# A change to a kernel

A Trainium2 kernel in Tile. Each change is traced through the code before it is run; then its result is given, and at the end why.

## The inputs

From the reference program:

~~~python
D_MODEL = 1024
BATCH = 1
SEQ = 512
DEPTH = 1
N_MEM = 256
EPS = 1e-6
GLA_HEADS = 4
GLA_DK = D_MODEL // (2 * GLA_HEADS)
GLA_DV = D_MODEL // GLA_HEADS
GLA_RANK = 16
GLA_GATE_NORM = 16.0
GLA_CHUNK = 64
DSA_HEADS = 8
DSA_KV_HEADS = 2
DSA_HD = D_MODEL // DSA_HEADS
IDX_HEADS = 8
IDX_DIM = 64
TOPK_MAX = 256
Q_BLOCK = 128
REL_BUCKETS = 32
REL_MAX_DIST = 128
X_HEADS = 4
X_HD = D_MODEL // X_HEADS
N_BRANCH = 3
SPLIT_SIZES = (
    GLA_HEADS * GLA_DK,
    GLA_HEADS * GLA_DK,
    GLA_HEADS * GLA_DV,
    GLA_RANK,
    GLA_HEADS * GLA_DV,
    DSA_HEADS * DSA_HD,
    DSA_KV_HEADS * DSA_HD,
    DSA_KV_HEADS * DSA_HD,
    IDX_HEADS * IDX_DIM,
    IDX_DIM,
    IDX_HEADS,
    DSA_HEADS * DSA_HD,
    X_HEADS * X_HD,
    X_HEADS * X_HD,
    N_BRANCH * D_MODEL,
)
W_IN_COLS = 11352
kernel_name = "hybrid_gla_dsa_memxattn_gated_merge"
_drawn_inputs = setup_inputs
def setup_inputs(seed: int = 0) -> dict:
    key = jax.random.key(seed)
    ks = jax.random.split(key, 16)
    D = D_MODEL
    def w(k, shape, fan_in):
        return jax.random.normal(k, shape, jnp.float32) * (fan_in ** -0.5)
    def gain(k, shape):
        return 1.0 + 0.05 * jax.random.normal(k, shape, jnp.float32)
    return {
        "x": jax.random.normal(ks[0], (BATCH, SEQ, D), jnp.float32),
        "mem": jax.random.normal(ks[1], (BATCH, N_MEM, D), jnp.float32),
        "g_pre": gain(ks[2], (DEPTH, D)),
        "g_post": gain(ks[3], (DEPTH, D)),
        "g_mem": gain(ks[4], (DEPTH, D)),
        "w_in": w(ks[5], (DEPTH, D, W_IN_COLS), D),
        "w_gla_a_up": w(ks[6], (DEPTH, GLA_RANK, GLA_HEADS * GLA_DK), GLA_RANK),
        "b_gla_a": 0.1 * jax.random.normal(ks[7], (DEPTH, GLA_HEADS * GLA_DK), jnp.float32),
        "g_gla": gain(ks[8], (DEPTH, GLA_DV)),
        "rel_bias": 0.5 * jax.random.normal(ks[9], (REL_BUCKETS, DSA_HEADS), jnp.float32),
        "w_mem_kv": w(ks[10], (DEPTH, D, 2 * X_HEADS * X_HD), D),
        "w_gla_out": w(ks[11], (DEPTH, GLA_HEADS * GLA_DV, D), GLA_HEADS * GLA_DV),
        "w_dsa_out": w(ks[12], (DEPTH, DSA_HEADS * DSA_HD, D), DSA_HEADS * DSA_HD),
        "w_x_out": w(ks[13], (DEPTH, X_HEADS * X_HD, D), X_HEADS * X_HD),
        "w_o": w(ks[14], (DEPTH, D, D), D),
    }
def setup_inputs(seed=0):
    import zlib
    import numpy as np
    out = dict(_drawn_inputs(seed))
    spreads = {}
    factors = {'g_mem': 8.0, 'w_gla_a_up': 5.002, 'b_gla_a': 8.0, 'g_gla': 8.0, 'rel_bias': 6.899}
    for name, (base, spread) in spreads.items():
        noise = np.random.default_rng([zlib.crc32(name.encode()), seed]).standard_normal(out[name].shape)
        drawn = base * np.exp(spread * noise) if base else spread * noise
        out[name] = __import__('jax').numpy.asarray(drawn.astype(out[name].dtype))
    for name, factor in factors.items():
        out[name] = (out[name] * factor).astype(out[name].dtype)
    return out
~~~

## The kernel

This version passes the check below. Parts that the changes do not touch are left out, as marked.

~~~python
import math
from contextlib import ExitStack
import numpy as np
import concourse.bass as bass
import concourse.tile as tile
from concourse import mybir
from concourse._compat import with_exitstack
F32 = mybir.dt.float32
F32R = mybir.dt.float32r
U8 = mybir.dt.uint8
AF = mybir.ActivationFunctionType
OP = mybir.AluOpType
AX = mybir.AxisListType
D = 1024
T = 512
M = 256
KT = 8
EPS = 1e-6
FMAX = 3.4028234663852886e38
FILL = -3.0e38
OFF = {}
_o = 0
# ... lines 23 to 27 left out
PAIRS = []
def _pair(name, a, b):
    PAIRS.append((name, a, b))
# ... lines 31 to 42 left out
NORMAL = ("gv", "dv")
PIDX = {n: i for i, (n, _, _) in enumerate(PAIRS)}
@with_exitstack
def trunk(ctx, tc, x, x_t, mem, w_in, w_c, w_kv, w_out, w_o, cols, g_mem, g_post, w_up, rel, onehot, out):
    nc = tc.nc
    pe, act, dve, pool, sp = nc.tensor, nc.scalar, nc.vector, nc.gpsimd, nc.sync
    const = ctx.enter_context(tc.tile_pool(name="const", bufs=1))
    keep = ctx.enter_context(tc.tile_pool(name="keep", bufs=1))
    wp = ctx.enter_context(tc.tile_pool(name="wp", bufs=1))
    wk = ctx.enter_context(tc.tile_pool(name="wk", bufs=1))
    sm = ctx.enter_context(tc.tile_pool(name="sm", bufs=24))
    ps = ctx.enter_context(tc.tile_pool(name="ps", bufs=1, space=bass.MemoryType.PSUM))
    dr = ctx.enter_context(tc.tile_pool(name="dr", bufs=1, space=bass.MemoryType.DRAM))
    NW2 = 19
    PSB = {"mm": 2, "at": 3, "tp": 2, "ac": 1}
    def psum(tag, name):
        return ps.tile([128, 512], F32, name=name, tag=tag, bufs=PSB[tag])
    def s8(name, n):
        return sm.tile([128, n], F32, name=name, tag="sm", padded_shape=[128, 8])
    def w2(name, dt=F32, n=512):
        return wk.tile([128, n], dt, name=name, tag="w2", bufs=NW2)
    def w4(name, dt=F32, n=1024):
        return wk.tile([128, n], dt, name=name, tag="w4", bufs=4)
    def k2(tag, name, dt=F32, n=512):
        return keep.tile([128, n], dt, name=name, tag=tag, bufs=8)
    def kv4(name, shape, dt):
        return keep.tile([128] + shape, dt, name=name, tag="kva", bufs=4)
    def f(ap):
        return ap.bitcast(F32)
    def high(hi, src, scale=1.0):
        act.activation(hi, src, AF.Copy, scale=scale)
    def low(lo, src, hi, scale=1.0):
        if isinstance(scale, float) and scale == 1.0:
            dve.tensor_tensor(lo, src, f(hi), op=OP.subtract)
        else:
            dve.scalar_tensor_tensor(lo, src, scale, f(hi), op0=OP.mult, op1=OP.subtract)
    def split(hi, lo, src, scale=1.0):
        high(hi, src, scale)
        low(lo, src, hi, scale)
    def mm3(o, lh, ll, rh, rl, first=True, last=True):
        pe.matmul(o, lh, rh, start=first, stop=False)
        pe.matmul(o, lh, rl, start=False, stop=False)
        pe.matmul(o, ll, rh, start=False, stop=last)
    chunks, loads = [], []
    def add_chunks(src, normal, n=2):
        loads.append([src, n, None])
        for i in range(n):
            chunks.append([len(loads) - 1, i, normal, None])
    state = {"load": 0, "split": 0}
    def load_next(parts=1):
        if state["load"] == len(loads):
            return
        e = loads[state["load"]]
        state["load"] += 1
        src, n, _ = e
        e[2] = wp.tile([128, n, 1024], F32, name="wraw", tag="wraw", bufs=2)
        for i in range(parts):
            c = slice(i * n // parts, (i + 1) * n // parts)
            sp.dma_start(e[2][:, c], src[:, c])
    def chunk_shape(normal):
        if normal is None:
            return [128, 2, 512], "p (k m) -> p k m", dict(m=512)
        if normal:
            return [128, 2, 4, 128], "p (c k m) -> p c k m", dict(c=2, m=128)
        return [128, KT, 128], "p (k m) -> p k m", dict(m=128)
    def split_next(dst=None):
        c = state["split"]
        state["split"] += 1
        li, i, normal, _ = chunks[c]
        shape, pat, kw = chunk_shape(normal)
        if dst is None:
            dst = [wp.tile(shape, F32R, name=n, tag=n, bufs=4) for n in ("whi", "wlo")]
        src = loads[li][2][:, i].rearrange(pat, **kw)
        high(dst[0], src)
        late.append((low, (dst[1], src, dst[0])))
        chunks[c][3] = dst
        if i == loads[li][1] - 1:
            load_next()
    late = []
    def flush():
        while late:
            fn, a = late.pop(0)
            fn(*a)
    def need(c, now=False):
        while state["split"] <= min(c, len(chunks) - 1):
            split_next()
        if now:
            flush()
    units, slots = [], {}
    where = {}
    def unit(name, quarter, done):
        where[name] = len(units)
        units.append((quarter, done))
    def at(name, s, fn, *a):
        slots.setdefault(4 * where[name] + s, []).append((fn, a))
    def unit_t(name, rhs, done, n=T):
        c = len(units)
        o = []
        def quarter(q):
            if q == 0:
                o.append(psum("mm", name))
            wh, wl = chunks[c][3]
            for k in (2 * q, 2 * q + 1):
                rh, rl = rhs(k)
                mm3(o[0][:, :n], wh[:, k], wl[:, k], rh, rl, k == 0, k == KT - 1)
        unit(name, quarter, lambda: done(o[0]))
    def unit_n(name, first, lhs, tiles, done):
        o = []
        def quarter(q):
            if q == 0:
                o.append(psum("mm", name))
            n = len(tiles)
            for i in range(2 * n * q, 2 * n * q + 2 * n):
                j, k = divmod(i, KT)
                wh, wl = chunks[first + k // 4][3]
                ah, al = lhs(k, tiles[j])
                mm3(o[0][:, 256 * j:256 * j + 256], ah, al, wh[:, :, k % 4], wl[:, :, k % 4],
                    k == 0, k == KT - 1)
        unit(name, quarter, lambda: done(o[0]))
    hh = keep.tile([128, KT, T], F32R, name="hh", tag="hh")
    hl = keep.tile([128, KT, T], F32R, name="hl", tag="hl")
    def h_rhs(k):
        return hh[:, k], hl[:, k]
    def h_lhs(k, tt):
        t = slice(128 * tt, 128 * tt + 128)
        return hh[:, k, t], hl[:, k, t]
    gh, gl = [], []
    def g_rhs(k):
        return gh[k], gl[k]
    def g_lhs(k, tt):
        t = slice(128 * tt, 128 * tt + 128)
        return gh[k][:, t], gl[k][:, t]
    def win_t(name, done, **kw):
        add_chunks(w_in[PIDX[name]], False)
        for i in range(2):
            unit_t(f"{name}.{i}", kw.get("rhs", h_rhs), lambda p, i=i: done(i, p), kw.get("n", T))
    def win_n(name, done, lhs=h_lhs):
        add_chunks(w_in[PIDX[name]], True)
        first = len(units)
        for i in range(2):
            unit_n(f"{name}.{i}", first, lhs, (2 * i, 2 * i + 1), lambda p, i=i: done(i, p))
    ident = const.tile([128, 128], F32)
    pool.memset(ident, 1.0)
    pool.affine_select(ident, ident, pattern=[[1, 128]], compare_op=OP.is_equal, fill=0.0,
                       base=0, channel_multiplier=-1)
    mhalf = const.tile([128, 8], F32)
    pool.memset(mhalf, -0.5)
    zeros = w2("zeros", F32R)
    dve.memset(f(zeros), 0.0)
    rmask = k2("yl", "rmask")
    pool.memset(rmask, 1.0)
    pool.memset(rmask.rearrange("p (c s) -> p c s", s=64)[:, :, 0:1], 0.0)
    uph = k2("yl", "uph", F32R)
    pool.memset(f(uph), 0.0)
    ar = k2("yl", "ar", F32R)
    pool.memset(f(ar), 0.0)
    cmask_f = w2("cmask_f", n=128)
    pool.memset(cmask_f, 1.0)
    pool.affine_select(cmask_f, cmask_f, pattern=[[1, 128]], compare_op=OP.is_ge, fill=0.0,
                       base=0, channel_multiplier=-1)
    cmask = const.tile([128, 128], U8)
    attz = const.tile([128, 4, 128], F32)
    pool.memset(attz, 0.0)
    maskadd = [const.tile([128, 128 * (b + 1)], F32, name=f"madd{b}") for b in range(4)]
    pool.memset(maskadd[0], 0.0)
    pool.affine_select(maskadd[0], maskadd[0], pattern=[[-1, 128]], compare_op=OP.is_ge,
                       fill=-1e30, base=0, channel_multiplier=1)
    col = const.tile([128, 14], F32)
    ba, ggla, gpre = col[:, 0:4], col[:, 4:6], col[:, 6:14]
    def rstd_of(v, n):
        r = s8("rstd", n)
        pool.tensor_tensor(r, v, mhalf[:, :n], op=OP.pow)
        return r
    def norm_sq(xt, xn):
        ss = s8("ss", 2)
        for i in range(2):
            act.activation(xn[i], xt[i], AF.Square, scale=1.0 / 32, accum_out=ss[:, i:i + 1])
        return ss
    def norm_scale(xt, xn, ss, g):
        v = s8("var", 1)
        dve.scalar_tensor_tensor(v, ss[:, 0:1], EPS, ss[:, 1:2], op0=OP.add, op1=OP.add)
        r = rstd_of(v, 1)
        for i in range(2):
            dve.scalar_tensor_tensor(xn[i], xt[i], r[:, 0:1], g[i], op0=OP.mult, op1=OP.mult)
    def norm_turn(xn, dst, tags=("tp", "tp")):
        pts = []
        for i in range(2):
            p = psum(tags[i], "xps")
            for j in range(4):
                pe.transpose(p[:, 128 * j:128 * j + 128], xn[i][:, 128 * j:128 * j + 128], ident)
            pts.append(p.rearrange("p (k t) -> p k t", k=4))
            high(dst(i)[0], pts[i])
        return lambda: [low(dst(i)[1], pts[i], dst(i)[0]) for i in range(2)]
    R = {}
    def dv_done(tt, p):
        split(R["dvh"][:, tt], R["dvl"][:, tt], p[:, :256], R["rstd"][:, tt:tt + 1])
    win_n("dv", None)
    def dv_half(half, po):
        wh, wl = chunks[half][3]
        for p, ks in ((0, (0, 1)), (0, (2, 3)), (1, (0, 1, 2, 3)), (2, (0, 1, 2, 3))):
            for k in ks:
                for tt in range(4):
                    ah, al = g_lhs(4 * half + k, tt)
                    pe.matmul(po[tt][:, :256], al if p == 1 else ah, (wl if p == 2 else wh)[:, :, k],
                              start=half + p + k == 0, stop=(half, p, k) == (1, 2, 3))
    def rstd_row():
        p = psum("tp", "rps")
        for tt in range(4):
            pe.matmul(p[:, 128 * tt:128 * tt + 128], R["rstd"][:, tt:tt + 1].to_broadcast([128, 128]),
                      ident, start=True, stop=True)
        R["row"] = w2("row")
        act.activation(R["row"], p, AF.Copy)
    def h_norm(k):
        xt = R["xt"][k // 2][:, k % 2]
        dve.scalar_tensor_tensor(xt, xt, gpre[:, k:k + 1], R["row"], op0=OP.mult, op1=OP.mult)
        split(hh[:, k], hl[:, k], xt)
    def pc_done(o):
        p = w2("pc")
        dve.tensor_tensor(p, o, R["row"], op=OP.mult)
        ikh, ikl = k2("yl", "ikh", F32R), k2("yl", "ikl", F32R)
        alow = k2("yl", "alow")
        high(ar[64:80], p[64:80])
        act.activation(alow[64:128], p[64:128], AF.Copy)
        high(ikh[0:64], p[0:64])
        low(ikl[0:64], p[0:64], ikh[0:64])
        sp.dma_start(f(ar[32:48]), f(ar[64:80]))
        sp.dma_start(f(ikh[64:128]), f(ikh[0:64]))
        sp.dma_start(f(ikl[64:128]), f(ikl[0:64]))
        R.update(ikh=ikh, ikl=ikl, alow=alow)
    def gate_operands():
        alow, up = R["alow"], R["upraw"]
        t = w2("at_", F32R)
        high(t[96:112], alow[96:112])
        low(ar[96:112], alow[96:112], t[96:112])
        high(uph[64:80], up[64:80])
        high(uph[96:112], up[96:112])
        high(t[32:48], up[32:48])
        low(uph[32:48], up[32:48], t[32:48])
    iw = const.tile([128, 4, 8], F32)
    def turn_iw():
        p = psum("tp", "iwps")
        for tt in range(4):
            pe.transpose(p[:, 64 * tt:64 * tt + 64],
                         R["alow"][64:128, 128 * tt:128 * tt + 128], ident[64:128, 64:128])
        act.activation(iw, p[:, 0:256].rearrange("p (t c) -> p t c", t=4)[:, :, 16:24], AF.Copy,
                       scale=(8.0 ** -0.5) * (64.0 ** -0.5))
    add_chunks(w_c, False, 1)
    unit_t("pc", g_rhs, pc_done)
    GV = {}
    def gv_done(h, i, p):
        if i == 0:
            GV[h] = [w4(n, F32R).rearrange("p (t d) -> p t d", t=4) for n in ("vh", "vl")]
        vh, vl = GV[h]
        if h == 0:
            for j in range(2):
                tt = 2 * i + j
                split(vh[:, tt], vl[:, tt], p[:, 256 * j:256 * j + 256], R["rstd"][:, tt:tt + 1])
            return
        split(vh[:, 2 * i:2 * i + 2], vl[:, 2 * i:2 * i + 2], p.rearrange("p (t d) -> p t d", t=2))
    win_n("gv0", lambda i, p: gv_done(0, i, p), g_lhs)
    def gate_log(h):
        if h == 0:
            R["e"] = [kv4("ebig", [2, 512], F32) for _ in range(2)]
            R["m"] = []
        p = psum("at", "pla")
        pe.matmul(p, uph[:, 128 * h:128 * h + 128], ar, start=True, stop=True)
        e = R["e"][h // 2][:, h % 2]
        act.activation(e, p, AF.Abs, bias=ba[:, h:h + 1])
        m = w2("la_m")
        dve.tensor_scalar(m, p, ba[:, h:h + 1], 0.0, op0=OP.add, op1=OP.min)
        act.activation(e, e, AF.Exp, scale=-1.0)
        R["m"].append(m)
    cum = []
    def gate_ln(i):
        act.activation(R["e"][i], R["e"][i], AF.Ln, bias=1.0)
    def gate_sum(h):
        m = R["m"][h]
        dve.tensor_tensor(m, m, R["e"][h // 2][:, h % 2], op=OP.subtract)
        c = k2("yh", f"cum{h}")
        dve.tensor_tensor_scan(c, rmask, m, 0.0, op0=OP.mult, op1=OP.add)
        cum.append(c)
    for k in range(8):
        at(("pc", "gv0.0")[k // 4], k % 4, h_norm, k)
    at("gv0.0", 0, gate_operands)
    at("gv0.0", 2, turn_iw)
    for h in range(4):
        at("gv0.1", h, gate_log, h)
    iqs = []
    def iq_done(i, p):
        ev, od = k2("acc", "iqe", F32R, 384), k2("acc", "iqo", F32R, 384)
        high(ev[0:64], p[0:64, :384])
        high(od[64:128], p[64:128, :384])
        l = w2("iql", F32R, 384)
        low(l[0:64], p[0:64, :384], ev[0:64])
        low(l[64:128], p[64:128, :384], od[64:128])
        sp.dma_start(f(ev[64:128]), f(l[0:64]))
        sp.dma_start(f(od[0:64]), f(l[64:128]))
        iqs.extend([ev, od])
    for i in range(2):
        win_t(f"iq{i}", iq_done, n=384, rhs=lambda k: (hh[:, k, 128:512], hl[:, k, 128:512]))
    at("iq0.0", 2, gate_ln, 0)
    at("iq0.0", 3, gate_ln, 1)
    def score(b, h):
        n = 128 * (b + 1)
        sc = maskadd[b]
        qsl = slice(128 * (b - 1), 128 * b)
        p = psum("at", "pis")
        pe.matmul(p[:, :n], iqs[h][:, qsl], R["ikh"][:, :n], start=True, stop=False)
        pe.matmul(p[:, :n], iqs[h][:, qsl], R["ikl"][:, :n], start=False, stop=True)
        r = w2("relu")
        act.activation(r[:, :n], p[:, :n], AF.Relu)
        if h == 0:
            dve.tensor_scalar(sc, r[:, :n], iw[:, b, 0:1], None, op0=OP.mult)
        else:
            dve.scalar_tensor_tensor(sc, r[:, :n], iw[:, b, h:h + 1], sc, op0=OP.mult, op1=OP.add)
        if h == 7:
            pool.affine_select(sc[:, 128 * b:n], sc[:, 128 * b:n], pattern=[[-1, 128]],
                               compare_op=OP.is_ge, fill=FILL, base=0, channel_multiplier=1)
    M8 = {}
    def topk_max():
        for b in range(1, 4):
            M8[b] = s8("m8", 8)
            dve.max(out=M8[b], in_=maskadd[b])
    def topk_drop():
        for b in range(1, 4):
            dve.match_replace(out=maskadd[b], in_to_replace=M8[b], in_values=maskadd[b],
                              imm_value=-FMAX)
    def topk_mask():
        for sc in maskadd[1:]:
            dve.tensor_scalar(sc, sc, -FMAX, -1e30, op0=OP.not_equal, op1=OP.mult)
    SKEW = 128 * 641
    bs = dr.tile([8, 640], F32, name="bs")
    bd = dr.tile([8, SKEW], F32, name="bd")
    def bias_load():
        R["oh"] = w4("oh", n=640)
        sp.dma_start(R["oh"][0:32], onehot)
    def bias_rows():
        brow = w4("brow", n=640)
        for c0, c1 in ((0, 512), (512, 640)):
            p = psum("at", "prel")
            pe.matmul(p[0:8, :c1 - c0], R["relt"], R["oh"][0:32, c0:c1], start=True, stop=True)
            act.activation(brow[0:8, c0:c1], p[0:8, :c1 - c0], AF.Copy)
        sp.dma_start(bs, brow[0:8, 0:640])
    def bias_spread():
        sp.dma_start(bd.rearrange("h (p m) -> h p m", m=641)[:, :, 0:640],
                     bs[:, None, :].to_broadcast([8, 128, 640]))
    acc = [None] * 8
    yh = [None] * 8
    yl = [None] * 8
    zs = {}
    def y_split(i, y):
        yh[i], yl[i] = k2("yh", f"yh{i}", F32R), k2("yl", f"yl{i}", F32R)
        split(yh[i], yl[i], y)
    def z_done(name, i, p):
        th = w2("th")
        act.activation(th, p, AF.Tanh, scale=0.5)
        dve.scalar_tensor_tensor(th, th, 1.0, p, op0=OP.add, op1=OP.mult)
        zs[name, i] = th
    def z_units(name):
        win_t(name, lambda i, p: z_done(name, i, p))
    gth = {}
    def gate_done(b, j, p):
        th = w2("gth")
        act.activation(th, p, AF.Tanh, scale=0.5)
        gth[b, j] = th
    def gate_units(b, jp):
        win_t(f"gate{b}{jp}", lambda i, p: gate_done(b, 2 * jp + i, p))
    def out_done(b, j, p):
        th = gth[b, j]
        if b == 0:
            acc[j] = k2("acc", f"acc{j}")
            dve.scalar_tensor_tensor(acc[j], th, 1.0, p, op0=OP.add, op1=OP.mult)
        else:
            dve.scalar_tensor_tensor(th, th, 1.0, p, op0=OP.add, op1=OP.mult)
            dve.tensor_tensor(acc[j], acc[j], th, op=OP.add)
    def out_units(b, jp):
        add_chunks(w_out[4 * b + jp], False)
        for i in range(2):
            j = 2 * jp + i
            unit_t(f"out{b}{j}", lambda k: (yh[k], yl[k]), lambda p, j=j: out_done(b, j, p))
    def c8(ap):
        return ap.rearrange("p (c s) -> p c s", s=64)
    G = [dict() for _ in range(4)]
    def gla_pair(h, name, n):
        if h:
            return [k2("acc", name + e, F32R, n) for e in "hl"]
        if name == "q2":
            return [w2(name + e, F32R, n) for e in "hl"]
        t = kv4(name, [2, 512], F32R)
        return t[:, 0, :n], t[:, 1, :n]
    def gla_exps(h):
        g, c = G[h], cum[h]
        eb, enb, et = w2("eb"), w2("enb"), w2("et")
        dve.tensor_tensor(c8(et), c8(c)[:, :, 63:64].to_broadcast([128, 8, 64]), c8(c),
                          op=OP.subtract)
        act.activation(eb, c, AF.Exp, scale=1.0 / 16)
        act.activation(enb, c, AF.Exp, scale=-1.0 / 16)
        act.activation(et, et, AF.Exp, scale=1.0 / 16)
        dec = c8(eb)[:, :, 63]
        pd = s8("pd", 4)
        dve.tensor_tensor(pd, dec[:, 0:8:2], dec[:, 1:8:2], op=OP.mult)
        g.update(eb=eb, enb=enb, et=et, pd=pd)
    def gla_q(h, p):
        g = G[h]
        eb = g["eb"]
        qd = w2("qd")
        dve.scalar_tensor_tensor(qd, p, 128.0 ** -0.5, eb, op0=OP.mult, op1=OP.mult)
        q2 = w2("q2", n=384)
        act.activation(c8(q2)[:, 0:6:2], c8(qd)[:, 2:8:2], AF.Copy)
        dve.tensor_tensor(c8(q2)[:, 1:6:2], c8(qd)[:, 3:8:2],
                          c8(eb)[:, 2:8:2, 63:64].to_broadcast([128, 3, 64]), op=OP.mult)
        q2h, q2l = gla_pair(h, "q2", 384)
        split(q2h, q2l, q2)
        g.update(qd=qd, q2h=q2h, q2l=q2l)
    def gla_k(h, p):
        g = G[h]
        kd, kte, kk = w2("kd"), w2("kte", n=256), w2("kk", n=384)
        et, eb = g["et"], g["eb"]
        dve.tensor_tensor(kd, p, g["enb"], op=OP.mult)
        dve.tensor_tensor(c8(kte), c8(p)[:, 0:8:2], c8(et)[:, 0:8:2], op=OP.mult)
        kk3 = kk.rearrange("p (c s) -> p c s", s=128)
        dve.tensor_tensor(kk3[:, :, 64:128], c8(p)[:, 1:6:2], c8(et)[:, 1:6:2], op=OP.mult)
        dve.tensor_tensor(kk3[:, :, 0:64], c8(kte)[:, 0:3],
                          c8(eb)[:, 1:6:2, 63:64].to_broadcast([128, 3, 64]), op=OP.mult)
        g.update(kd=kd, kte=kte, kk=kk)
    def gla_att(h, half):
        g = G[h]
        if half == 0:
            g["pa"] = psum("at", "pa")
        pa, qd = g["pa"], g["qd"]
        for p in (2 * half, 2 * half + 1):
            s = slice(128 * p, 128 * p + 128)
            pe.matmul(pa[:, s], g["kd"][:, s], qd[:, s], start=True, stop=True,
                      skip_group_check=True)
            pe.matmul(pa[0:64, 128 * p + 64:128 * p + 128], g["kte"][:, 64 * p:64 * p + 64],
                      qd[:, 128 * p + 64:128 * p + 128], start=True, stop=True,
                      skip_group_check=True)
        if half:
            dve.copy_predicated(attz, cmask[:, None, :].to_broadcast([128, 4, 128]),
                                pa.rearrange("p (a b) -> p a b", b=128))
            ah, al = [t.rearrange("p (a b) -> p a b", b=128) for t in gla_pair(h, "a", 512)]
            split(ah, al, attz)
            g.update(ah=ah, al=al)
    def gla_turn_k(h):
        g = G[h]
        tk = psum("tp", "tk")
        for p in range(3):
            pe.transpose(tk[:, 128 * p:128 * p + 128], g["kk"][:, 128 * p:128 * p + 128], ident)
        kkh, kkl = gla_pair(h, "kk", 384)
        split(kkh, kkl, tk[:, :384])
        g.update(kkh=kkh, kkl=kkl, S=[None])
    def gla_state(h, p):
# ... lines 495 to 499 left out
        S = w2("S", n=256)
# ... lines 501 to 514 left out
        on = g["on"]
        po = psum("at", "po")
# ... lines 517 to 535 left out
    def gla_y(h, i):
        to = psum("tp", "to")
        on = G[h]["on"]
        for p in range(4):
            pe.transpose(to[:, 128 * p:128 * p + 128],
                         on[:, 256 * p + 128 * i:256 * p + 128 * i + 128], ident)
        y = zs[f"gz{h}", i]
        dve.scalar_tensor_tensor(y, to, ggla[:, i:i + 1], y, op0=OP.mult, op1=OP.mult)
        y_split(2 * h + i, y)
# ... lines 545 to 550 left out
    Q = [dict() for _ in range(4)]
    def dk_done(i, p):
        if i == 0:
            R["kh"], R["kl"] = kv4("kh", [2, 512], F32R), kv4("kl", [2, 512], F32R)
        split(R["kh"][:, i], R["kl"][:, i], p)
    def dq_done(hp, i, p):
        qh, ql = w2("dqh", F32R), w2("dql", F32R)
        split(qh, ql, p, 128.0 ** -0.5)
        Q[hp][i] = qh, ql
    def dsa_start(hp):
        q = Q[hp]
        q["toe"] = [w2("toe") for _ in range(2)]
        for i in range(2):
            sp.dma_start(q["toe"][i], bass.AP(tensor=bd.tensor,
                                              offset=bd.offset + (2 * hp + i) * SKEW + 127,
                                              ap=[[640, 128], [1, 512]]))
        q["y"] = [w2("ydsa") for _ in range(2)]
    def dsa_bias(hp, c):
        qb, i = divmod(c, 2)
        n = 128 * (qb + 1)
        bm = w2("bm")
        pool.tensor_tensor(bm[:, :n], Q[hp]["toe"][i][:, 384 - 128 * qb:512], maskadd[qb], op=OP.add)
        Q[hp]["bm", c] = bm
# ... lines 574 to 603 left out
    def dsa_low(hp, c):
        qb, i = divmod(c, 2)
        q = Q[hp]
        pth, ptl = q["pt", qb]
        low(ptl[:, :qb + 1, i], q["tp", c], pth[:, :qb + 1, i])
    def dsa_norm(hp, c):
        n = 128 * (c // 2 + 1)
        bm = Q[hp]["bm", c]
        rc = s8("rc", 1)
        dve.reciprocal(rc, Q[hp]["su", c])
        dve.tensor_scalar(bm[:, :n], bm[:, :n], rc[:, 0:1], None, op0=OP.mult)
# ... lines 615 to 620 left out
        po = psum("ac", "pov")
# ... lines 622 to 628 left out
    def dsa_end(hp, i):
        y_split(2 * hp + i, Q[hp]["y"][i])
    def dsa_schedule(hp, name, step):
        def put(s, fn, *a):
            at(name, s, fn, hp, *a)
        put(-3, dsa_start)
        for c in range(8):
            put(4 + step * c, dsa_norm, c)
        for c in range(8):
            s = 2 + step * c
            put(max(s - 2, 1), dsa_bias, c)
            put(s, dsa_probs, c)
            put(s + 5, dsa_turn, c)
            put(s + 7, dsa_low, c)
            if c % 2:
                put(s + 9, dsa_out, c // 2)
# ... lines 645 to 654 left out
    def mem_load():
        gm = w4("gm")
        sp.dma_start(gm, bass.AP(tensor=g_mem.tensor, offset=g_mem.offset, ap=[[0, 128], [1, D]]))
        R["gm"] = gm
        R["mt"] = []
        for tt in range(2):
            mt = w4("mt")
            sp.dma_start(mt, mem[128 * tt:128 * tt + 128])
            R["mt"].append(mt)
        for i in range(2):
            mh.append(kv4(f"mh{i}", [4, 256], F32R))
            ml.append(kv4(f"ml{i}", [4, 256], F32R))
    def mem_sq(tt):
        xt = [R["mt"][tt][:, 512 * i:512 * i + 512] for i in range(2)]
        xn = [w2("xn") for _ in range(2)]
        R["mx", tt] = xt, xn, norm_sq(xt, xn)
    def mem_scale(tt):
        xt, xn, ss = R["mx", tt]
        norm_scale(xt, xn, ss, [R["gm"][:, 512 * i:512 * i + 512] for i in range(2)])
    def mem_turn(tt):
        t = slice(128 * tt, 128 * tt + 128)
        norm_turn(R["mx", tt][1], lambda i: (mh[i][:, :, t], ml[i][:, :, t]))()
    X = [dict() for _ in range(4)]
    def xq_done(h, i, p):
        qh, ql = w2("xqh", F32R), w2("xql", F32R)
        split(qh, ql, p, 1.0 / 16)
        X[h][i] = qh, ql
    def mk_done(h, i, p):
        if i == 0:
            X[h]["mk"] = w2("mkh", F32R), w2("mkl", F32R)
        a, b = X[h]["mk"]
        split(a[:, 256 * i:256 * i + 256], b[:, 256 * i:256 * i + 256], p[:, :256])
    def mv_done(h, i, p):
        if i == 0:
            X[h]["mv"] = w2("mvh", F32R), w2("mvl", F32R)
        a, b = X[h]["mv"]
        split(a[:, 256 * i:256 * i + 256], b[:, 256 * i:256 * i + 256], p[:, :256])
    def m_rhs(k):
        return mh[k // 4][:, k % 4], ml[k // 4][:, k % 4]
    def m_lhs(k, i):
        s = slice(128 * i, 128 * i + 128)
        return mh[k // 4][:, k % 4, s], ml[k // 4][:, k % 4, s]
    def xq_units(h):
        win_t(f"xq{h}", lambda i, p: xq_done(h, i, p))
    def mkv_units(h):
        add_chunks(w_kv[h], False)
        for i in range(2):
            unit_t(f"mk{h}.{i}", m_rhs, lambda p, i=i: mk_done(h, i, p), M)
        add_chunks(w_kv[4 + h], True)
        first = len(units)
        for i in range(2):
            unit_n(f"mv{h}.{i}", first, m_lhs, (i,), lambda p, i=i: mv_done(h, i, p))
    def x_logits(h, i, j):
        c = X[h]
        if j == 0:
            c["lg", i] = psum("at", "xlg")
        lg = c["lg", i]
        mkh, mkl = c["mk"]
# ... lines 713 to 716 left out
        if j:
            nm = s8("xnm", 2)
            dve.tensor_reduce(nm, lg.rearrange("p (t m) -> p t m", t=2), axis=AX.X, op=OP.max,
                              negate=True)
            e, su = w2("xe"), s8("xsu", 2)
            for j in range(2):
# ... lines 723 to 725 left out
    def x_norm(h, i):
        e, su = X[h]["e", i]
        rc = s8("xrc", 2)
        dve.reciprocal(rc, su)
        for j in range(2):
            dve.tensor_scalar(e[:, 256 * j:256 * j + 256], e[:, 256 * j:256 * j + 256],
                              rc[:, j:j + 1], None, op0=OP.mult)
    def x_turn(h, i):
        c = X[h]
        e = c["e", i][0]
        if i == 0:
            c["pt"] = [w4(n, F32R).rearrange("p (m t) -> p m t", m=2) for n in ("xpth", "xptl")]
        pth, ptl = c["pt"]
        tp = psum("tp", "xtp")
        for m in range(2):
            for j in range(2):
                pe.transpose(tp[:, 256 * m + 128 * j:256 * m + 128 * j + 128],
                             e[:, 256 * j + 128 * m:256 * j + 128 * m + 128], ident)
        t = slice(256 * i, 256 * i + 256)
        split(pth[:, :, t], ptl[:, :, t], tp.rearrange("p (m t) -> p m t", m=2))
    def x_out(h, i):
        c = X[h]
        pth, ptl = c["pt"]
        mvh, mvl = c["mv"]
        po = psum("ac", "xpo")
        for m in range(2):
            vsl = slice(256 * m + 128 * i, 256 * m + 128 * i + 128)
            mm3(po, mvh[:, vsl], mvl[:, vsl], pth[:, m], ptl[:, m], m == 0, m == 1)
        y = zs[f"xz{h}", i]
        dve.tensor_tensor(y, po, y, op=OP.mult)
        y_split(2 * h + i, y)
    xq_units(0)
# ... lines 758 to 773 left out
    out_units(2, 3)
    mg = [None] * 8
    def merged(j):
        mg[j] = w2(f"mgh{j}", F32R), w2(f"mgl{j}", F32R)
        split(mg[j][0], mg[j][1], acc[j], 0.25)
    F = {}
    def fin_load():
        F["g"] = [w2("gp") for _ in range(2)]
        for i in range(2):
            sp.dma_start(F["g"][i], bass.AP(tensor=g_post.tensor, offset=g_post.offset + 512 * i,
                                            ap=[[0, 128], [1, 512]]))
        F["x"] = []
        for tt in range(4):
            xt = w4("xres")
            sp.dma_start(xt, x[128 * tt:128 * tt + 128])
            F["x"].append(xt)
        F["o"] = [kv4(f"osb{t}", [1024], F32) for t in range(4)]
        F["ss"] = [s8(f"ssq{t}", 2) for t in range(4)]
        F["w"] = [keep.tile([128, 4, 1024], F32R, name=f"wB{n}", tag=n) for n in ("hh", "hl")]
    def fin_done(half, tt, p):
        hsl = slice(512 * half, 512 * half + 512)
        o, ss = F["o"][tt], F["ss"][tt]
        sq = w2("sq")
        act.activation(sq, p, AF.Square, scale=1.0 / 32, accum_out=ss[:, half:half + 1])
        if half:
            v = s8("var", 1)
            dve.scalar_tensor_tensor(v, ss[:, 0:1], EPS, ss[:, 1:2], op0=OP.add, op1=OP.add)
            r = rstd_of(v, 1)
        dve.tensor_tensor(o[:, hsl], p, F["g"][half], op=OP.mult)
        if half:
            for i in range(2):
                isl = slice(512 * i, 512 * i + 512)
                dve.scalar_tensor_tensor(o[:, isl], o[:, isl], r[:, 0:1], F["x"][tt][:, isl],
                                         op0=OP.mult, op1=OP.add)
                (sp, act)[i].dma_start(out[128 * tt:128 * tt + 128, isl], o[:, isl])
    def fin_unit(half, tt):
        first = wo_first + 4 * half
        o = []
        def quarter(q):
            if q == 0:
                o.append(psum("mm", "pfin"))
            t = slice(128 * tt, 128 * tt + 128)
            wh, wl = chunks[first + q][3]
            for k in (2 * q, 2 * q + 1):
                mm3(o[0], mg[k][0][:, t], mg[k][1][:, t], wh[:, k % 2], wl[:, k % 2],
                    k == 0, k == KT - 1)
        unit(f"fin{half}{tt}", quarter, lambda: fin_done(half, tt, o[0]))
    wo_first = len(chunks)
    for i in range(4):
        add_chunks(w_o[i], None)
    for half in range(2):
        for tt in range(4):
            fin_unit(half, tt)
    def split_b(i):
        split_next([w[:, i].rearrange("p (k m) -> p k m", m=512) for w in F["w"]])
    for i in range(24):
        at("gqk0.0", 2+i, score, 1 + i // 8, i % 8)
    for h in range(4):
        at("iq0.1", 1 + 4 * h, gate_sum, h)
    at("gqk0.0", 0, gla_exps, 0)
    for h in range(1, 4):
        at(f"gz{h - 1}.1", 0, gla_exps, h)
    for h in range(4):
        z = f"gz{h}"
        if h == 0:
            at(z + ".0", 0, gla_att, h, 0)
            at(z + ".0", 1, gla_att, h, 1)
            at(z + ".0", 2, gla_turn_k, h)
            for p in range(3):
                at(z + ".1", 2*p, gla_state, h, p)
            after = 6
        else:
            v = f"gv{h}"
            at(v + ".1", 0, gla_att, h, 0)
            at(v + ".1", 1, gla_att, h, 1)
            at(v + ".1", 2, gla_turn_k, h)
            for p in range(3):
                at(z + ".0", 2+p, gla_state, h, p)
            after = 2
        at(z + ".1", after, gla_out, h, 0)
        at(z + ".1", after + 2, gla_out, h, 1)
        at(z + ".1", after + 10, gla_y, h, 0)
        at(z + ".1", after + 12, gla_y, h, 1)
    for i in range(16):
        at("gv1.0", 2 + 7 * i, topk_max)
        at("gv1.0", 5 + 7 * i, topk_drop)
    at("gv1.0", 2 + 7 * 16, topk_mask)
    at("iq0.0", 0, bias_load)
    at("iq1.0", 1, bias_rows)
    at("gz1.0", 0, bias_spread)
    dsa_schedule(0, "gate02.0", 3)
    for i in range(2):
        at("dq1.0", i, dsa_end, 0, i)
    for hp in range(1, 4):
        dsa_schedule(hp, f"dz{hp}.1", 2)
        for i in range(2):
            at(f"dz{hp}.1", 26 + i, dsa_end, hp, i)
    at("gate12.0", 0, mem_load)
    for tt in range(2):
        at("out14", 4 * tt, mem_sq, tt)
        at("out14", 4 * tt + 2, mem_scale, tt)
        at("out14", 4 * tt + 5, mem_turn, tt)
    for h in range(4):
        n = f"mv{h}.0"
        for i in range(2):
            for j in range(2):
                at(n, 1 + 4 * i + 2 * j, x_logits, h, i, j)
        at(n, 5, x_norm, h, 0)
        at(n, 9, x_norm, h, 1)
        at(n, 9, x_turn, h, 0)
        at(n, 11, x_turn, h, 1)
        at(n, 13 if h == 0 else 17, x_out, h, 0)
        at(n, 15 if h == 0 else 19, x_out, h, 1)
    at("out24", 1, fin_load)
    for j in range(7):
        at(f"out2{j + 1}", 1, merged, j)
    at("fin00", 0, merged, 7)
    for i in range(4):
        at(f"fin0{i}", 1, split_b, i)
    with tc.manual_schedule():
        R["xt"] = [w4(f"xt{k}").rearrange("p (k t) -> p k t", k=2) for k in range(4)]
        xs = [kv4(f"x{tt}", [1024], F32) for tt in range(4)]
        act.dma_start(col, cols)
        wdv = wp.tile([128, 2, 1024], F32, name="wraw", tag="wraw", bufs=2)
        loads[0][2] = wdv
        state["load"] = 1
        for half in range(2):
            sp.dma_start(wdv[:, half], loads[0][0][:, half])
            for k in (2 * half, 2 * half + 1):
                sp.dma_start(R["xt"][k], x_t[:, 2 * k:2 * k + 2])
        sp.dma_start(xs[0], x[0:128])
        sp.dma_start(xs[1], x[128:256])
        load_next()
        sp.dma_start(xs[2], x[256:384])
        sp.dma_start(xs[3], x[384:512])
        R["upraw"] = w2("upraw")
        for r0 in (32, 64, 96):
            sp.dma_start(R["upraw"][r0:r0 + 16], w_up)
        R["relt"] = const.tile([32, 8], F32, name="relt")
        sp.dma_start(R["relt"], rel)
        warm = s8("warm", 1)
        act.activation(warm[0:1], f(zeros)[0:1, 0:1], AF.Square)
        idle = psum("ac", "idle")
        for i in range(12):
            pe.matmul(idle, zeros[:, 0:128], zeros, start=True, stop=True)
        po = [psum(t, "dvps") for t in ("mm", "mm", "at", "at")]
        for half in range(2):
            need(half, True)
            for k in range(4 * half, 4 * half + 4):
                gh.append(k2("yh", f"gh{k}", F32R))
                gl.append(k2("acc", f"gl{k}", F32R))
                split(gh[k], gl[k], R["xt"][k // 2][:, k % 2], gpre[:, k:k + 1])
            dv_half(half, po)
        ss, v = s8("ss", 4), s8("var", 4)
        for tt in range(4):
            act.activation(xs[tt], xs[tt], AF.Square, scale=1.0 / 32, accum_out=ss[:, tt:tt + 1])
        dve.tensor_scalar(v, ss, EPS, None, op0=OP.add)
        R["rstd"] = const.tile([128, 4], F32, name="rstd")
        pool.tensor_tensor(R["rstd"], v, mhalf[:, :4], op=OP.pow)
        rstd_row()
        need(2, True)
        R["dvh"], R["dvl"] = kv4("dvh", [4, 256], F32R), kv4("dvl", [4, 256], F32R)
        for tt in range(4):
            dv_done(tt, po[tt])
        dve.tensor_copy(cmask, cmask_f)
        need(3, True)
        for u in range(2, len(units)):
            quarter, done = units[u]
            for s in range(4):
                quarter(s)
                flush()
                if s == 1 and u < wo_first:
                    need(u + 2)
                if s == 3 and u + 2 < wo_first and chunks[u + 2][2]:
                    need(u + 3)
                if s == 2 and u == wo_first - 1 or s == 0 and u == wo_first:
                    need(u + 3, True)
                if s == 3:
                    done()
                for fn, a in slots.pop(4 * u + s, []):
                    fn(*a)
        for k in sorted(slots):
            for fn, a in slots[k]:
                fn(*a)
def _bucket(d):
    d = max(d, 0)
    if d < 16:
        return d
    return min(31, 16 + int(math.log(d / 16.0) / math.log(8.0) * 16))
def _layout(inputs):
    def pairs(w, starts, normal=False):
        w4 = w.reshape(KT, 128, w.shape[1])
        r = []
        for s in starts:
            a = np.stack([w4[:, :, c:c + 128] for c in s], 0)
            if normal:
                a = a.reshape(2, 2, 4, 128, 128).transpose(3, 1, 0, 2, 4)
            else:
                a = a.transpose(2, 0, 1, 3)
            r.append(a.reshape(128, len(s), 1024))
        return np.ascontiguousarray(np.stack(r))
    w = np.asarray(inputs["w_in"])[0]
    a = {}
    a["x"] = np.ascontiguousarray(np.asarray(inputs["x"])[0])
    a["x_t"] = np.ascontiguousarray(a["x"].T.reshape(KT, 128, T).transpose(1, 0, 2))
    a["mem"] = np.ascontiguousarray(np.asarray(inputs["mem"])[0])
    a["w_in"] = np.concatenate([pairs(w, [p[1:]], p[0][:2] in NORMAL) for p in PAIRS])
# ... lines 981 to 984 left out
    wc[:, 96:112] = wc[:, 64:80]
    a["w_c"] = pairs(wc, [(0,)])[0]
    four = [(256 * j, 256 * j + 128) for j in range(4)]
    wkv = np.asarray(inputs["w_mem_kv"])[0]
    a["w_kv"] = np.concatenate([pairs(wkv, four), pairs(wkv[:, D:], four, True)])
    a["w_out"] = np.concatenate([pairs(np.asarray(inputs[n])[0], four)
                                 for n in ("w_gla_out", "w_dsa_out", "w_x_out")])
    wo = np.asarray(inputs["w_o"])[0].reshape(2, 2, 2, 128, 2, 512)
    a["w_o"] = np.ascontiguousarray(wo.transpose(4, 0, 3, 1, 2, 5).reshape(4, 128, 2, 1024))
    a["cols"] = np.ascontiguousarray(np.concatenate([
        np.asarray(inputs["b_gla_a"])[0].reshape(4, 128).T,
        np.asarray(inputs["g_gla"])[0].reshape(2, 128).T,
        np.asarray(inputs["g_pre"])[0].reshape(KT, 128).T], axis=1))
    a["g_mem"] = np.ascontiguousarray(np.asarray(inputs["g_mem"])[0:1])
    a["g_post"] = np.ascontiguousarray(np.asarray(inputs["g_post"])[0:1])
# ... lines 1000 to 1006 left out
def build(arrays):
    import concourse.bacc as bacc
    nc = bacc.Bacc("TRN2", target_bir_lowering=False, num_devices=1)
    aps = [nc.dram_tensor(n, v.shape, mybir.dt.from_np(v.dtype), kind="ExternalInput").ap()
           for n, v in arrays.items()]
    out = nc.dram_tensor("out", (T, D), F32, kind="ExternalOutput").ap()
    with tile.TileContext(nc) as tc:
        trunk(tc, *aps, out)
    return nc
def kernel(**inputs):
    from concourse.bass_utils import run_bass_kernel_spmd
    arrays = _layout(inputs)
    nc = build(arrays)
    r = run_bass_kernel_spmd(nc, [arrays], core_ids=[0])
    return r.results[0]["out"].reshape(1, T, D)
~~~

## The check

Each version is built for the chip and then run in the instruction-level simulator with its race detector on. The run must end, and the outputs must be finite and agree with the reference within bounds. A version can fail by a data race, a semaphore race, a deadlock, NaN or inf, wrong values, a read of memory that it has not written, or a refusal by the build. The simulator fills memory that was never written with NaN and refuses most reads of bytes that still belong to an earlier tile. Tile gives a tile its slot at its first write; tiles of one tag take their slots in the order in which the code first writes them, while other ready work may be reordered; a deadlock over slots is found when the kernel is built. The race detector takes semaphore waits and drains, with what follows from them, as order. Queue order serves between TensorE's matmuls and transposes, except in the row-tile case below; on another engine it does not order a compute instruction's write after an earlier compute instruction's read, whatever the distance. It also counts as data races, when nothing orders them, two engines on one PSUM bank and 32-partition quadrant, reads included; two matmuls from different row tiles of one tiling mode into one bank and quadrant; and two Pool instructions in which different Q7 cores both read or both write the same 16 partitions, the cores being counted from each operand's start partition. A wait on an engine's compute instruction covers its earlier compute instructions. Most reads of SBUF or PSUM bytes last written under another tensor's name are refused, padding included.

## Change 1, to the kernel above

~~~diff
--- before.py
+++ after.py
@@ -235,6 +235,8 @@
         return lambda: [low(dst(i)[1], pts[i], dst(i)[0]) for i in range(2)]
     R = {}
     def dv_done(tt, p):
+        if tt == 0:
+            R["dvh"], R["dvl"] = kv4("dvh", [4, 256], F32R), kv4("dvl", [4, 256], F32R)
         split(R["dvh"][:, tt], R["dvl"][:, tt], p[:, :256], R["rstd"][:, tt:tt + 1])
     win_n("dv", None)
     def dv_half(half, po):
@@ -253,9 +255,11 @@
         R["row"] = w2("row")
         act.activation(R["row"], p, AF.Copy)
     def h_norm(k):
-        xt = R["xt"][k // 2][:, k % 2]
-        dve.scalar_tensor_tensor(xt, xt, gpre[:, k:k + 1], R["row"], op0=OP.mult, op1=OP.mult)
-        split(hh[:, k], hl[:, k], xt)
+        if k < KT:
+            xt = R["xt"][k // 2][:, k % 2]
+            dve.scalar_tensor_tensor(xt, xt, gpre[:, k:k + 1], R["row"], op0=OP.mult, op1=OP.mult)
+        if k:
+            split(hh[:, k - 1], hl[:, k - 1], R["xt"][(k - 1) // 2][:, (k - 1) % 2])
     def pc_done(o):
         p = w2("pc")
         dve.tensor_tensor(p, o, R["row"], op=OP.mult)
@@ -286,8 +290,6 @@
                          R["alow"][64:128, 128 * tt:128 * tt + 128], ident[64:128, 64:128])
         act.activation(iw, p[:, 0:256].rearrange("p (t c) -> p t c", t=4)[:, :, 16:24], AF.Copy,
                        scale=(8.0 ** -0.5) * (64.0 ** -0.5))
-    add_chunks(w_c, False, 1)
-    unit_t("pc", g_rhs, pc_done)
     GV = {}
     def gv_done(h, i, p):
         if i == 0:
@@ -300,6 +302,8 @@
             return
         split(vh[:, 2 * i:2 * i + 2], vl[:, 2 * i:2 * i + 2], p.rearrange("p (t d) -> p t d", t=2))
     win_n("gv0", lambda i, p: gv_done(0, i, p), g_lhs)
+    add_chunks(w_c, False, 1)
+    unit_t("pc", g_rhs, pc_done)
     def gate_log(h):
         if h == 0:
             R["e"] = [kv4("ebig", [2, 512], F32) for _ in range(2)]
@@ -321,27 +325,40 @@
         c = k2("yh", f"cum{h}")
         dve.tensor_tensor_scan(c, rmask, m, 0.0, op0=OP.mult, op1=OP.add)
         cum.append(c)
-    for k in range(8):
-        at(("pc", "gv0.0")[k // 4], k % 4, h_norm, k)
-    at("gv0.0", 0, gate_operands)
-    at("gv0.0", 2, turn_iw)
-    for h in range(4):
-        at("gv0.1", h, gate_log, h)
+    at("gv0.0", 0, rstd_row)
+    for tt in range(4):
+        at("pc", tt // 2, lambda tt=tt: dv_done(tt, R["dvps"][tt]))
+    for k in range(9):
+        at("gv0.0", 3 + k, h_norm, k)
     iqs = []
-    def iq_done(i, p):
-        ev, od = k2("acc", "iqe", F32R, 384), k2("acc", "iqo", F32R, 384)
-        high(ev[0:64], p[0:64, :384])
-        high(od[64:128], p[64:128, :384])
+    def iq_done(u, i, o):
+        if u == 0:
+            p = w2("iqf", n=384)
+            dve.tensor_tensor(p, o[:, :384], R["row"][:, 128:512], op=OP.mult)
+            tag = ("yl", None)[i]
+        else:
+            p, tag = o[:, :384], "acc"
+        ev, od = [k2(tag, n, F32R, 384) if tag else w2(n, F32R, 384) for n in ("iqe", "iqo")]
+        high(ev[0:64], p[0:64])
+        high(od[64:128], p[64:128])
         l = w2("iql", F32R, 384)
-        low(l[0:64], p[0:64, :384], ev[0:64])
-        low(l[64:128], p[64:128, :384], od[64:128])
+        low(l[0:64], p[0:64], ev[0:64])
+        low(l[64:128], p[64:128], od[64:128])
         sp.dma_start(f(ev[64:128]), f(l[0:64]))
         sp.dma_start(f(od[0:64]), f(l[64:128]))
         iqs.extend([ev, od])
-    for i in range(2):
-        win_t(f"iq{i}", iq_done, n=384, rhs=lambda k: (hh[:, k, 128:512], hl[:, k, 128:512]))
-    at("iq0.0", 2, gate_ln, 0)
-    at("iq0.0", 3, gate_ln, 1)
+    def iq_rhs(u):
+        if u:
+            return lambda k: (hh[:, k, 128:512], hl[:, k, 128:512])
+        return lambda k: (gh[k][:, 128:512], gl[k][:, 128:512])
+    for u in range(2):
+        win_t(f"iq{u}", lambda i, p, u=u: iq_done(u, i, p), n=384, rhs=iq_rhs(u))
+    at("iq0.0", 0, gate_operands)
+    at("iq0.0", 2, turn_iw)
+    for h in range(4):
+        at("iq0.1", h, gate_log, h)
+    at("iq1.0", 0, gate_ln, 0)
+    at("iq1.0", 1, gate_ln, 1)
     def score(b, h):
         n = 128 * (b + 1)
         sc = maskadd[b]
@@ -829,7 +846,7 @@
     for i in range(24):
         at("gqk0.0", 2+i, score, 1 + i // 8, i % 8)
     for h in range(4):
-        at("iq0.1", 1 + 4 * h, gate_sum, h)
+        at("iq1.0", 2 + 2 * h, gate_sum, h)
     at("gqk0.0", 0, gla_exps, 0)
     for h in range(1, 4):
         at(f"gz{h - 1}.1", 0, gla_exps, h)
@@ -858,8 +875,8 @@
         at("gv1.0", 2 + 7 * i, topk_max)
         at("gv1.0", 5 + 7 * i, topk_drop)
     at("gv1.0", 2 + 7 * 16, topk_mask)
-    at("iq0.0", 0, bias_load)
-    at("iq1.0", 1, bias_rows)
+    at("iq0.0", 3, bias_load)
+    at("iq1.1", 1, bias_rows)
     at("gz1.0", 0, bias_spread)
     dsa_schedule(0, "gate02.0", 3)
     for i in range(2):
@@ -891,8 +908,8 @@
     for i in range(4):
         at(f"fin0{i}", 1, split_b, i)
     with tc.manual_schedule():
-        R["xt"] = [w4(f"xt{k}").rearrange("p (k t) -> p k t", k=2) for k in range(4)]
-        xs = [kv4(f"x{tt}", [1024], F32) for tt in range(4)]
+        R["xt"] = [kv4(f"xt{k}", [2, 512], F32) for k in range(4)]
+        xs = [w4(f"x{tt}") for tt in range(4)]
         act.dma_start(col, cols)
         wdv = wp.tile([128, 2, 1024], F32, name="wraw", tag="wraw", bufs=2)
         loads[0][2] = wdv
@@ -901,11 +918,9 @@
             sp.dma_start(wdv[:, half], loads[0][0][:, half])
             for k in (2 * half, 2 * half + 1):
                 sp.dma_start(R["xt"][k], x_t[:, 2 * k:2 * k + 2])
-        sp.dma_start(xs[0], x[0:128])
-        sp.dma_start(xs[1], x[128:256])
         load_next()
-        sp.dma_start(xs[2], x[256:384])
-        sp.dma_start(xs[3], x[384:512])
+        for tt in range(4):
+            sp.dma_start(xs[tt], x[128 * tt:128 * tt + 128])
         R["upraw"] = w2("upraw")
         for r0 in (32, 64, 96):
             sp.dma_start(R["upraw"][r0:r0 + 16], w_up)
@@ -916,27 +931,23 @@
         idle = psum("ac", "idle")
         for i in range(12):
             pe.matmul(idle, zeros[:, 0:128], zeros, start=True, stop=True)
-        po = [psum(t, "dvps") for t in ("mm", "mm", "at", "at")]
+        R["dvps"] = [psum(t, "dvps") for t in ("at", "at", "at", "ac")]
         for half in range(2):
             need(half, True)
             for k in range(4 * half, 4 * half + 4):
                 gh.append(k2("yh", f"gh{k}", F32R))
                 gl.append(k2("acc", f"gl{k}", F32R))
                 split(gh[k], gl[k], R["xt"][k // 2][:, k % 2], gpre[:, k:k + 1])
-            dv_half(half, po)
+            dv_half(half, R["dvps"])
+        need(3, True)
         ss, v = s8("ss", 4), s8("var", 4)
         for tt in range(4):
             act.activation(xs[tt], xs[tt], AF.Square, scale=1.0 / 32, accum_out=ss[:, tt:tt + 1])
+        dve.tensor_copy(cmask, cmask_f)
         dve.tensor_scalar(v, ss, EPS, None, op0=OP.add)
         R["rstd"] = const.tile([128, 4], F32, name="rstd")
         pool.tensor_tensor(R["rstd"], v, mhalf[:, :4], op=OP.pow)
-        rstd_row()
-        need(2, True)
-        R["dvh"], R["dvl"] = kv4("dvh", [4, 256], F32R), kv4("dvl", [4, 256], F32R)
-        for tt in range(4):
-            dv_done(tt, po[tt])
-        dve.tensor_copy(cmask, cmask_f)
-        need(3, True)
+        need(4, True)
         for u in range(2, len(units)):
             quarter, done = units[u]
             for s in range(4):
~~~

### Trace

1. Hunks in diff order.
- `dv_done`: at `tt == 0` it now takes `dvh`, `dvl` (tag `kva`, 4 slots).
- `h_norm(k)`: scales `xt` row k and splits row k-1, for k = 0..8.
- `w_c` chunk and unit `pc` move behind `gv0`.
- `rstd_row`, `dv_done` and `h_norm` become slot calls.
- `iq_done` takes `u`; iq0 reads `gh`/`gl` and is scaled by `row`, and its operands go to `yl` and `w2` instead of `acc`. Gate steps move by about one unit.
- `gate_sum`, `bias_load`, `bias_rows` move.
- Prologue: `xt` moves to `kva`, `xs` to `w4`; `x` DMAs follow `load_next()`; `dvps` uses PSUM tags at, at, at, ac; `need(4, True)` replaces the former order.

2. Numbering. Units and chunks are now dv 0,1; gv0 2,3; pc 4; iq0 5,6; iq1 7,8. `unit_n` has `first = len(units)` = 2 and `unit_t` for pc has c = 4, matching the chunks. Loads are dv 0, gv0 1, w_c 2, iq0 3, iq1 4. Slots are 4*unit + s: gv0.0 is 8..11, gv0.1 12..15, pc 16..19, iq0.0 20..23, iq0.1 24..27, iq1.0 28..31, iq1.1 32..35. All names passed to `at` in the new lines exist when it is called.

3. Does `h_norm` cover each row? `at("gv0.0", 3 + k, h_norm, k)` gives slots 11..19. k=0 only scales row 0; k=4 (slot 15) scales row 4 and splits row 3; k=8 (slot 19) only splits row 7. The row tile is written by `rstd_row` at slot 8. `hh` is first read by iq1 at slot 28. Every row is complete by then.

4. Tag `kva`. The four `xt` tiles fill it. `dvh` and `dvl` are first written at slot 16 and need two releases. `xt[0]` (rows 0,1) has its last read in `h_norm(2)` at slot 13; `xt[1]` (rows 2,3) in `h_norm(4)` at slot 15. Both precede slot 16 in the code. The two `ebig` tiles come at slot 24, after row 7's split at slot 19. From there the tag holds the old set `dvh, dvl, ebig, ebig`. No cycle of slots arises.

5. Tag `w4`. `xs` holds all four; the last accessor is the in-place Square in the prologue. `vh`, `vl` come with `gv_done(0, 0, p)` at slot 11, `oh` at 23, `brow` at slot 33. Four tiles fit. Shapes: `kv4(..., [2, 512], F32)` matches `x_t[:, 2 * k:2 * k + 2]`, and `xs` is [128, 1024] like the `x` rows.

6. PSUM. `idle` holds `ac` and is only written by matmuls; the fourth `dvps` takes that bank next, its group beginning with `start=half + p + k == 0`. The `dvps` tiles stay until slots 16 and 17. Does another call want `at` or `ac` before that? `rstd_row` uses `tp`, the units use `mm`, `turn_iw` uses `tp` at 22, and the first `at` is `gate_log` at 24. None does. ScalarE and VectorE both read a `dvps` bank in `split`; `low` needs `hi`, so the data dependency orders that pair.

7. Weight slots. `whi`/`wlo` have 4. `need(3, True)` fills them with 0..3; chunk 4 takes chunk 0's after `dv_half` has been issued. Chunk 5, split at u=3, takes chunk 1's; chunk 6, split at u=4, takes chunk 2's, whose last reader is gv0.1 (unit 3). In `wraw` (2 slots), chunk 3's split calls `load_next()` for load 3 before `low` of chunk 3 is emitted; the sync-queue DMA waits for that VectorE read. Could VectorE wait on the same queue meanwhile? The `flush()` in `need` follows directly and reads only gv0 data, loaded earlier. Chunk 4 then frees load 2 for load 4 the same way.

8. Deferred lows in the loop. At u=4, s=1, `need(6)` issues load 5 ahead of `low` of chunk 6. Calls before the next flush are two `dv_done` and `h_norm(6)`, without DMA. At u=8, s=1, load 6 can stand in front of `bias_rows`' store, yet nothing before the flush awaits `bs`. The queue moves on at that flush.

9. Is iq0 still right in value? `gh` is `xt * gpre` without the row factor; `dve.tensor_tensor(p, o[:, :384], R["row"][:, 128:512], op=OP.mult)` supplies it for tokens 128..511, one PSUM and one SBUF input. iq1 uses normalised `hh`. `iqs.extend` runs at the ends of units 5, 6, 7, 8, so head order stays. The halves of `ev`, `od` not written by ScalarE come by the two DMAs under the same tiles; `score` reads columns up to 384 only.

10. Tags for the new operands. `yl`: `rmask, uph, ar, ikh, ikl, alow` plus two make exactly 8; the later `yl` tiles wait until `gla_y`, by which time `uph`, `ar`, `alow` and `rmask` are done. `acc`: iq1's four tiles come at slots 31 and 35, `gl`'s last read is iq0.1 at slot 27. `yh`: `cum0` at slot 30, also after 27.

11. `w2`, 19 slots: `iqe`, `iqo` of iq0.1 live from slot 27 to the last score. At `gla_k(0)`: eb, enb, et, qd, q2h, q2l, kd, kte, kk, plus about two `relu` and these two, about 13. Near the second head's `gla_q` the count is about 16, with some tiles in omitted `gla_state` and `gla_out` lines unknown. The increase is two, and scores end soon after, so no overflow shows. Pool sizes do not change.

12. Gate chain. `pc_done` at the end of unit 4 writes `alow` and `ar`; `gate_operands` is at 20, `gate_log` 24..27, `gate_ln` 28 and 29, `gate_sum` 30, 32, 34, 36. `gla_exps(0)` at gqk0.0 needs only `cum[0]` from slot 30. `iw` from slot 22 precedes the scores. Tile supplies these waits, including the cross-engine and DMA ones.

13. Weighing. No step met a fault. The riskiest new access is `dvh`/`dvl` taking the slots of `xt[0]` and `xt[1]` at slot 16; `h_norm(4)` at slot 15, which splits row 3, closes it. The residual doubt is `w2` pressure through the omitted lines. The forecast is a pass.

Verdict before the run: it passes the check (chance of passing: 86 in 100).

### Result

The version passed the check.

## Why change 1 passed

A near version deadlocked:

~~~text
DeadlockException: Deadlock detected!
Tile vh_388 (needed by I-390, InstActivation from kernel.py::73) is waiting for a slot of tag 'w4' of pool 'wk' (bufs=4); all of that tag's slots are held by xt0_111, xt1_112, xt2_113, xt3_114.
Tile wraw_483 (needed by I-484, InstDMACopy from kernel.py::101) is waiting for a slot of tag 'wraw' (without tag= or offset=, a tile's tag is its name) of pool 'wp' (bufs=2); all of that tag's slots are held by wraw_302, wraw_319.
Tile pc_464 (needed by I-465, InstMatmult from kernel.py::83) is waiting for a slot of tag 'mm' of pool 'ps' (bufs=2); all of that tag's slots are held by gv0.0_324, gv0.1_395.
[cut]
~~~

From that version to this one:

~~~diff
--- before.py
+++ after.py
@@ -236,4 +236,6 @@
     R = {}
     def dv_done(tt, p):
+        if tt == 0:
+            R["dvh"], R["dvl"] = kv4("dvh", [4, 256], F32R), kv4("dvl", [4, 256], F32R)
         split(R["dvh"][:, tt], R["dvl"][:, tt], p[:, :256], R["rstd"][:, tt:tt + 1])
     win_n("dv", None)
@@ -326,5 +328,5 @@
     at("gv0.0", 0, rstd_row)
     for tt in range(4):
-        at("gv0.0", 1 + tt // 2, lambda tt=tt: dv_done(tt, R["dvps"][tt]))
+        at("pc", tt // 2, lambda tt=tt: dv_done(tt, R["dvps"][tt]))
     for k in range(9):
         at("gv0.0", 3 + k, h_norm, k)
@@ -907,6 +909,6 @@
         at(f"fin0{i}", 1, split_b, i)
     with tc.manual_schedule():
-        R["xt"] = [w4(f"xt{k}").rearrange("p (k t) -> p k t", k=2) for k in range(4)]
-        xs = [kv4(f"x{tt}", [1024], F32) for tt in range(4)]
+        R["xt"] = [kv4(f"xt{k}", [2, 512], F32) for k in range(4)]
+        xs = [w4(f"x{tt}") for tt in range(4)]
         act.dma_start(col, cols)
         wdv = wp.tile([128, 2, 1024], F32, name="wraw", tag="wraw", bufs=2)
@@ -947,5 +949,4 @@
         pool.tensor_tensor(R["rstd"], v, mhalf[:, :4], op=OP.pow)
         need(4, True)
-        R["dvh"], R["dvl"] = kv4("dvh", [4, 256], F32R), kv4("dvl", [4, 256], F32R)
         for u in range(2, len(units)):
             quarter, done = units[u]
~~~

The place most likely to break was the slot supply of tags `w4` and `kva` while `xt` stays live for the late `h_norm` calls. In the near version `xt` sat in `w4`, whose four slots were "held by xt0_111, xt1_112, xt2_113, xt3_114". `gv_done(0, 0, p)` runs at slot 11 and asks for `vh`, but `h_norm(0)` to `h_norm(8)` run at slots 11 to 19. `h_norm(0)` only scales row 0, and the later reads come after the split into `vh` in code order, which `tc.manual_schedule()` keeps on each engine, so no `xt` tile could be released; `wraw` and `pc` then waited behind it, likely through the engines' queues.

Here `xs` holds `w4`. Its last use is `act.activation(xs[tt], xs[tt], AF.Square, ...)` in the prologue, so `vh` and `vl` find free slots at 11.

`xt` now holds all of `kva`, so the next claim there had to be late: `dv_done` runs at `at("pc", tt // 2, ...)`, slots 16 and 17. `xt[0]` is last read by `h_norm(2)` (slot 13) and `xt[1]` by `h_norm(4)` (slot 15). The other two are free after slot 19, before `ebig` at 24. The rule that a tile takes its slot at its first write and in code order within a tag is stated under The check; it decides here together with `tc.manual_schedule()`, under which each engine issues its instructions in the order written; the message shows the failure.

On a chip. No chip run of this version is shown, and a pass in the simulator leaves that open.

The trace in hindsight. Steps 4 and 5 decided it: they count the holders of `kva` and `w4` against the slots of `h_norm`, `gv_done` and `dv_done`; `w4` is the tag on which the near version's message reports `vh` waiting, and `kva` is the tag that `xt` moved to. Step 13 names `dvh`/`dvl` at slot 16 as the riskiest access, while the near run failed on `vh`. The swap of `xs` and `xt` closes the wait of `vh`; it also makes `dvh`/`dvl` wait for `xt`, which the later `dv_done` closes. Two steps have false details, neither of which bears on the verdict. Step 1 says that `h_norm` becomes a slot call, but it was one before; it also says that the gate steps move by about one unit, but `gate_operands` goes from slot 12 to 20 and `gate_log` from 16..19 to 24..27, which is two units. Step 8 puts load 6 at u=8, s=1, but the split of chunk 8 at u=6, s=1 already issues load 6. Step 11 rested on left-out lines of `gla_state` and `gla_out`; the pass settles that `w2` does not deadlock.

To carry over. When a change delays the last reads of tiles that fill a tag, list every later first write in that tag and check that enough holders have had their last read earlier in code order.
